# A change to a kernel

A Trainium2 kernel in raw Bass. Each change is traced through the code before it is run; then its result is given, and at the end why.

## The inputs

From the reference program:

~~~python
D_MODEL = 1024
BATCH = 1
SEQ = 512
DEPTH = 2
HEAD_DIM = 64
FOURIER_WIDTH = D_MODEL // 4
FOURIER_CH = HEAD_DIM
N_FOURIER_GROUPS = FOURIER_WIDTH // FOURIER_CH
ATTN_WIDTH = D_MODEL // 2
N_Q_HEADS = ATTN_WIDTH // HEAD_DIM
N_KV_HEADS = 2
KV_WIDTH = N_KV_HEADS * HEAD_DIM
MEM_WIDTH = D_MODEL // 4
N_MEM_HEADS = MEM_WIDTH // HEAD_DIM
N_MEM = 256
MIX_WIDTH = FOURIER_WIDTH + ATTN_WIDTH + MEM_WIDTH
IN_WIDTH = FOURIER_WIDTH + ATTN_WIDTH + 2 * KV_WIDTH + MEM_WIDTH
WINDOW = 128
BLOCK = 128
ROPE_THETA = 10000.0
D_FF = -(-8 * D_MODEL // (3 * 256)) * 256
EPS = 1e-6
NEG_INF = -1e30
D_FF_2 = 2816
NORM_EPS = 1e-6
LRU_WIDTH = 512
LRU_HEADS = 8
LRU_HEAD_DIM = LRU_WIDTH // LRU_HEADS
LRU_CONV_WIDTH = 4
LRU_C = 8.0
MLA_HEADS = 8
QK_NOPE_DIM = 64
QK_ROPE_DIM = 32
V_HEAD_DIM = 64
Q_LORA_RANK = 384
KV_LORA_RANK = 256
Q_BLOCK = 128
CONV_CH = 512
CONV_WIDTH = 31
N_BRANCH = 3
IN_A = 2 * LRU_WIDTH
IN_B = Q_LORA_RANK + KV_LORA_RANK + QK_ROPE_DIM
def setup_inputs(seed=0):
    out = dict(first_inputs(seed))
    for name, value in second_inputs(seed + 1).items():
        if name != "x":
            out[name + "_2"] = value
    return out
def setup_inputs(seed=0):
    import zlib
    import numpy as np
    out = dict(_drawn_inputs(seed))
    spreads = {}
    factors = {'sink': 8.0,
     'ffn1_norm_2': 8.0,
     'mix_norm_2': 4.463,
     'lru_conv_b_2': 2.886,
     'lru_b_gate_2': 25.369,
     'q_norm_2': 8.0,
     'kv_norm_2': 8.0,
     'conv_dw_b_2': 20.977,
     'conv_ln_g_2': 64.0,
     'conv_ln_b_2': 64.0,
     'conv_b_out_2': 47.665,
     'ffn2_norm_2': 8.0,
     'final_norm_2': 21.48,
     'b_in_2': 2.826}
    for name, (base, spread) in spreads.items():
        noise = np.random.default_rng([zlib.crc32(name.encode()), seed]).standard_normal(out[name].shape)
        drawn = base * np.exp(spread * noise) if base else spread * noise
        out[name] = __import__('jax').numpy.asarray(drawn.astype(out[name].dtype))
    for name, factor in factors.items():
        out[name] = (out[name] * factor).astype(out[name].dtype)
    return out
~~~

## The kernel

This version passes the check below. Parts that the changes do not touch are left out, as marked.

~~~python
from contextlib import ExitStack
import numpy as np
import concourse.bass as bass
from concourse import mybir
F32 = mybir.dt.float32
F32R = mybir.dt.float32r
I32 = mybir.dt.int32
ALU = mybir.AluOpType
ACT = mybir.ActivationFunctionType
P = 128
DEPTH = 2
SEQ = 512
D = 1024
DC = D // P
TC = SEQ // P
# ... lines 16 to 90 left out
    before = np.where(i[None, :] >= i[:, None], 0.0, MASKED)
# ... lines 92 to 119 left out
    def one(self, name, by=1):
        self.n[name] = self.n.get(name, 0) + by
        return by
# ... lines 123 to 127 left out
    def next(self, name, by=1):
        self.one(name, by)
        return self.now(name)
# ... lines 131 to 153 left out
SEVEN_ORDER = [(v - (name == "P3"), name) for v in range(N_SEVEN + 1)
               for name in ("P1", "P7", "P3", "P6", "P4", "P2", "P5")
               if (v < N_SEVEN or name == "P3") and (v or name != "P3")]
SEVEN_AT = {key: n + 1 for n, key in enumerate(SEVEN_ORDER)}
N_PRODUCTS = len(SEVEN_ORDER)
COPY_AT = {key: n + 1 for n, key in enumerate(key for key in SEVEN_ORDER if key[1] not in ("P4", "P2"))}
LAST_USE = ("P1", "P1", "P7", "P7", "P6", "P6", "P4", "P4", "P2", "P5", "P3")
# ... lines 161 to 167 left out
def two_blocks(nc, t, out):
# ... lines 169 to 230 left out
    X_SUMS = {"B11": 1, "T3": 3, "T2": 5, "B12": 6, "T4": 7, "B21": 8, "T1": 9, "B22": 10}
    X_FORMS = {"B11": (seven_x[:, 0, :], seven_x[:, 1, :]), "T3": (seven_x[:, 2, :], seven_x[:, 3, :]),
               "T2": (seven_x[:, 4, :], seven_x[:, 5, :]), "T4": (seven_x[:, 6, :], seven_x[:, 7, :]),
# ... lines 234 to 238 left out
    def w_form(name, v, slot):
        if name in ("A11", "A12", "S3", "S2"):
            at = ("A11", "A12", "S3", "S2").index(name) * QUAD
            return w_hi[:, slot, at:at + QUAD], w_lo[:, slot, at:at + QUAD]
        if v == 0:
            at = ("S1", "S4", "A22").index(name)
# ... lines 245 to 247 left out
    def w_sum(name, v, slot):
        if name in ("S3", "S2"):
            at = ("S3", "S2").index(name) * QUAD + 2 * QUAD
            return w_sums[:, slot, at:at + QUAD]
        at = ("S1", "S4").index(name)
# ... lines 253 to 257 left out
    def x_sum(name):
        return x_sums[:, X_SUMS[name], :]
# ... lines 260 to 323 left out
            for b in range(TC):
                first, end = max(b - 1, 0), min(b + 2, TC)
                rows = []
                for r in range(4):
                    half, chunk = (r // 2) * HEAD, 2 * kv + r % 2
                    rows.append((q[half:half + HEAD, chunk, b * P:(b + 1) * P],
                                 k[half:half + HEAD, kv, first * P:end * P]))
                vs = [[v[:, j, kv * HEAD:(kv + 1) * HEAD]] * 2 for j in range(first, end)]
                quads.append(dict(rows=rows, n=(end - first) * P, vs=vs, sink=4 * kv,
                                  mask=c1["window"][:, (first - b + 1) * P:(end - b + 1) * P],
                                  out=y_mix[:, 2 + 2 * kv:4 + 2 * kv, b * P:(b + 1) * P]))
        return quads
    def memory_quads(q, k, v):
        quads = []
        for pair in range(MEM_HEADS // 2):
            for c in range(2):
                rows = []
                for r in range(4):
                    half, b = (r // 2) * HEAD, 2 * c + r % 2
                    rows.append((q[half:half + HEAD, pair, b * P:(b + 1) * P], k[half:half + HEAD, pair, :]))
                vs = [[v[:, j, h * HEAD:(h + 1) * HEAD] for h in (2 * pair, 2 * pair + 1)] for j in range(MEM // P)]
                quads.append(dict(rows=rows, n=MEM, vs=vs, sink=None, mask=causal[:, 0:MEM],
                                  out=y_mix[:, 6 + pair, 2 * c * P:2 * (c + 1) * P].rearrange("p (t e) -> p t e", t=2)))
        return quads
    def mla_row(r):
        return slice(r * (r + 1) // 2 * P, (r + 1) * (r + 2) // 2 * P)
    stack = ExitStack()
    with stack:
        G = [stack.enter_context(nc.psum_tensor(f"products{i}", [P, 2, SEQ], F32)) for i in range(2)]
        B4, B5, B6, B7 = (stack.enter_context(nc.psum_tensor(f"small{i}", [P, SEQ], F32)) for i in range(4))
        sems = {}
        def sem(name):
            sems[name] = stack.enter_context(nc.semaphore(name))
            return sems[name]
        raw_loaded = [sem("raw_loaded0"), sem("raw_loaded1")]
        hi_ready = sem("hi_ready")
        lo_ready = sem("lo_ready")
        piece_done = sem("piece_done")
        read_out = [sem("read_out0"), sem("read_out1")]
        consts_loaded, x_loaded, rows_zeroed = sem("consts_loaded"), sem("x_loaded"), sem("rows_zeroed")
        rows_loaded, pos_loaded, turned = sem("rows_loaded"), sem("pos_loaded"), sem("turned")
        turn_copied, angle, table = sem("turn_copied"), sem("angle"), sem("table")
        soft_in, soft_exp, setup_done = sem("soft_in"), sem("soft_exp"), sem("setup_done")
        sin_done = sem("sin_done")
        x_ready = sem("x_ready")
        src_ready = sem("src_ready")
        ah_ready, al_ready = sem("ah_ready"), sem("al_ready")
        sq_ready, sq_used = sem("sq_ready"), sem("sq_used")
        totals_ready = sem("totals_ready")
        sum_ready = sem("sum_ready")
        pow_asked, pow_done = sem("pow_asked"), sem("pow_done")
        diag_ready = sem("diag_ready")
        root_asked, root_done = sem("root_asked"), sem("root_done")
        dve_step, act_step, pool_step = sem("dve_step"), sem("act_step"), sem("pool_step")
        silu_ready, h_ready, hh_ready, hl_ready = (sem(n) for n in ("silu_ready", "h_ready", "hh_ready", "hl_ready"))
        half_ready, half_hi, half_lo = sem("half_ready"), sem("half_hi"), sem("half_lo")
        seven_done, part_copied = sem("seven_done"), sem("part_copied")
        sums_ready, form_hi, form_lo = sem("sums_ready"), sem("form_hi"), sem("form_lo")
        c11_ready, c21_ready, c22_ready = sem("c11_ready"), sem("c21_ready"), sem("c22_ready")
        y_copied = sem("y_copied")
        mem_loaded, c1_loaded, wf_zeroed, wf_loaded, dft_loaded = (
            sem(n) for n in ("mem_loaded", "c1_loaded", "wf_zeroed", "wf_loaded", "dft_loaded"))
        rot_ready, rot_used, rope_ready = sem("rot_ready"), sem("rot_used"), sem("rope_ready")
        swap_ready, swap_copied = sem("swap_ready"), sem("swap_copied")
        four_ready, four_copied = sem("four_ready"), sem("four_copied")
        s_ready, m_ready, e_ready, p_ready = (sem(n) for n in ("s_ready", "m_ready", "e_ready", "p_ready"))
        t_ready, pt_ready, o_ready, o_used = (sem(n) for n in ("t_ready", "pt_ready", "o_ready", "o_used"))
        fill_done, fill_read = sem("fill_done"), sem("fill_read")
        gate_zeroed, gate_loaded = sem("gate_zeroed"), sem("gate_loaded")
        branch_ready = sem("branch_ready")
        bias_done, xa_ready = sem("bias_done"), sem("xa_ready")
        gates_ready, sig_ready, e2_ready, v_ready = (sem(n) for n in ("gates_ready", "sig_ready", "e2_ready", "v_ready"))
        conv_done, mean_ready, centred, ln_ready = (sem(n) for n in ("conv_done", "mean_ready", "centred", "ln_ready"))
        gate_ready, merged_ready = sem("gate_ready"), sem("merged_ready")
        final_ready, tok_copied, stored = sem("final_ready"), sem("tok_copied"), sem("stored")
        Tally.carrier = sem("wait_carrier")
        row_loads = row_copies(t, rows, columns)
        n_setup_loads = 5
        block = stack.enter_context(nc.Block())
        def col(name, l, c, last=P):
            first, step = columns[name]
            return params[0:last, l * step + first + c:l * step + first + c + 1]
        row_order = (3, 2, 1, 0)
        score_banks = [B4[:], B5[:], B6[:], B7[:]]
        fill_bank, out_bank = G[0][:, 0, :], G[0][:, 1, :]
        window = window_quads(qT, kT, v_tok)
        quads = window + memory_quads(zmT, kmT, vm_tok)
        last_window = len(window)
        def turned_quad(n):
            return X[:, n % 2, :]
        def turn_bank(n):
            return G[1][:, n % 2, :]
        mix_squares = [tile[:, i, :] for tile, n in ((kT, 2), (qT, 4), (zmT, 2)) for i in range(n)]
        mix_order = sum(GROUPS, ())
        n_early = len(mix_order) - len(GROUPS[-1])
        mla_turned = [X[:, 2, :], X[:, 3, :]]
        mla_out = [G[0][:, 0, :], G[0][:, 1, :]]
        conv_squares = [glu[:, i, :] for i in range(LC)]
        lru_tanh, lru_square = (lru_tmp[:, 0, :], lru_tmp[:, 1, :]), (lru_tmp[:, 2, :], rs_b[:])
        rank_squares = [craw_sq[:, i, :] for i in range(5)]
        N_PAIRS = FC // 2
        SEVEN_TOTALS = {"seven_done": N_PRODUCTS, "part_copied": len(COPY_AT), "sums_ready": 2 * N_SEVEN,
                        "form_hi": 4 * N_SEVEN, "form_lo": 3 * N_SEVEN, "c11_ready": N_SEVEN, "c21_ready": N_SEVEN,
                        "c22_ready": N_SEVEN, "silu_ready": N_PAIRS, "h_ready": N_PAIRS}
        def z_bank(pair):
            return G[pair][:, 0, 0:HALF]
        def y_bank(pair):
            return G[pair][:, 1, 0:HALF]
        def w_bank(pair):
            return (B4, B5)[pair][:, 0:HALF]
        def gate_tiles(v):
            if v < 2:
# ... lines 436 to 523 left out
        def _(pe):
# ... lines 525 to 530 left out
            def piece(blocks, first=True, last=True, n=SEQ, fresh=None, hooks=None, signals=True, into=0, ends=False,
# ... lines 532 to 539 left out
                for b, k in order:
                    m, terms = blocks[b]
                    at, hi, lo = terms[k]
# ... lines 543 to 548 left out
                    for q, (w, x) in enumerate(((w_hi, hi), (w_hi, lo), (w_lo, hi))):
# ... lines 550 to 556 left out
            def tall(nk, width, hi, lo, k0=0, blocks=2, **how):
                piece([(P, [(k * width + b * P, hi[:, k0 + k, :], lo[:, k0 + k, :]) for k in range(nk)])
                       for b in range(blocks)], **how)
            def full(fresh=None, blocks=2, hi=a_hi, lo=a_lo, n=SEQ, hooks=None, **how):
                take_unit()
                tall(DC, blocks * P, hi, lo, blocks=blocks, fresh=fresh, n=n, hooks=hooks, **how)
            def sum_channels(n=SEQ):
                pe.wait_ge(sq_used, c.now("sq_used"))
                for i in range(n // P):
                    mm = pe.matmul(B7[:, i:i + 1], X[:, 1, i * P:(i + 1) * P], ones[:, 0:1], start=True, stop=True)
                mm.then_inc(sum_ready, 1)
            def sum_groups(totals, columns=B7[:]):
                pe.wait_ge(totals_ready, c.next("totals_ready"))
                for g, total in enumerate(totals):
                    for i in range(TC):
                        at = g * TC + i
                        mm = pe.matmul(columns[:, at:at + 1], total[:, i * P:(i + 1) * P], ones[:, 0:1], start=True, stop=True)
                mm.then_inc(sum_ready, 1)
            def spread_groups(totals, banks):
                for bank, total in zip(banks, totals):
                    pe.wait_ge(diag_ready, c.next("diag_ready"))
                    pe.matmul(bank, ones[:], total, start=True, stop=True).then_inc(sum_ready, 1)
            def spread(n=SEQ):
                pe.wait_ge(diag_ready, c.next("diag_ready"))
                pe.matmul(B7[:, 0:n], ones[:], X[:, 1, 0:n], start=True, stop=True).then_inc(sum_ready, 1)
            def seven():
                at = {name: c.now(name) for name in SEVEN_TOTALS}
                halves = c.now("half_lo")
                first_unit, first_group = c.unit, c.group
                for v, name in SEVEN_ORDER:
                    slot, pair = (first_unit + v) % 2, (first_group + v) % 2
                    if name == "P1":
                        w, x, out, starts = "A11", "B11", z_bank(pair), True
                        pe.wait_ge(form_lo, at["form_lo"] + 3 * v + 1)
                        if v < 2:
                            pe.wait_ge(read_out[pair], c.now(f"read_out{pair}") + 1)
                        else:
                            pe.wait_ge(part_copied, at["part_copied"] + COPY_AT[v - 2, "P3"])
                    elif name == "P7":
                        w, x, out, starts = "S3", "T3", y_bank(pair), True
                        pe.wait_ge(form_lo, at["form_lo"] + 3 * v + 2)
                        if v >= 2:
                            pe.wait_ge(c21_ready, at["c21_ready"] + v - 1)
                    elif name == "P6":
                        w, x, out, starts = "S2", "T2", z_bank(pair), False
                        pe.wait_ge(part_copied, at["part_copied"] + COPY_AT[v, "P1"])
                    elif name == "P4":
                        w, x, out, starts = "A22", "T4", y_bank(pair), False
                        pe.wait_ge(part_copied, at["part_copied"] + COPY_AT[v, "P7"])
                        pe.wait_ge(lo_ready, c.next("lo_ready"))
                        c.unit += 1
                    elif name == "P2":
                        w, x, out, starts = "A12", "B21", w_bank(pair), True
                        if v >= 2:
                            pe.wait_ge(c11_ready, at["c11_ready"] + v - 1)
                    elif name == "P5":
                        w, x, out, starts = "S1", "T1", z_bank(pair), False
                        pe.wait_ge(form_lo, at["form_lo"] + 3 * v + 3)
                        pe.wait_ge(part_copied, at["part_copied"] + COPY_AT[v, "P6"])
                    else:
                        w, x, out, starts = "S4", "B22", z_bank(pair), False
                        pe.wait_ge(part_copied, at["part_copied"] + COPY_AT[v, "P5"])
                    if v == 0:
                        pe.wait_ge(half_lo, halves + ("P1", "P7", "P6", "P4", "P2", "P5", "P3").index(name) + 1)
                    (wh, wl), (xh, xl) = w_form(w, v, slot), X_FORMS[x]
                    for k in range(4):
                        cut, part = slice(k * P, (k + 1) * P), slice(k * HALF, (k + 1) * HALF)
                        for q, (ww, xx) in enumerate(((wh, xh), (wh, xl), (wl, xh))):
                            mm = pe.matmul(out, ww[:, cut], xx[:, part], start=starts and k == 0 and q == 0,
                                           stop=name in ("P2", "P3", "P4") and k == 3 and q == 2, skip_group_check=True)
                    mm.then_inc(seven_done, 1)
                pe.wait_ge(part_copied, at["part_copied"] + COPY_AT[N_SEVEN - 2, "P3"])
                pe.wait_ge(c21_ready, at["c21_ready"] + N_SEVEN)
                for name in SEVEN_TOTALS:
                    c.one(name, SEVEN_TOTALS[name])
                c.one("half_lo", 7)
            def sums_beside(early=False):
                c.one("sq_used", DC)
                return {(0, 0): sum_channels, (1, 0): spread} if early else {(0, 6): sum_channels, (1, 5): spread}
            def ffn(post_norm, early=False):
                full(fresh="al_ready")
                full(hooks=sums_beside(early))
                for _ in range(2 * N_PLAIN - 2):
                    full()
                seven()
                pairs = c.now("hl_ready")
                c.one("hl_ready", FC // 2)
                for _ in c.turns(pe, 0, 2, PER_TURN["ffn_out"], "ffn_out"):
                    for j in range(2):
                        for k0, nk in ((0, 8), (8, 8), (16, 6)):
                            take_unit()
                            tall(nk, 2 * P, h_hi, h_lo, k0=k0, first=k0 == 0, last=k0 == 16, pairs=pairs + k0 // 2)
                if post_norm:
                    c.one("sq_used", DC)
                    sum_channels()
                    spread()
            def latent_attention():
                for i in range(MLA_HEADS + 2):
                    if i < MLA_HEADS:
                        if i:
                            pe.wait_ge(m_ready, c.next("m_ready"))
                        for r in row_order:
                            n = (r + 1) * P
                            pe.matmul(score_banks[r][:, 0:n], q_head[0:QK, i, r * P:n], kv_head[0:QK, i, 0:n],
                                      start=True, stop=True).then_inc(s_ready, 1)
                    if i >= 2:
                        h = i - 2
                        out = mla_out[h // 2 % 2][h % 2 * HEAD:(h % 2 + 1) * HEAD, :]
                        def turn(kb):
                            for r in range(kb, TC):
                                at = mla_row(r).start + kb * P
                                mm = pe.transpose(turn_bank(kb)[:, (r - kb) * P:(r - kb + 1) * P],
                                                  mla_prob[h % 3][:, at:at + P], ident[:])
                            mm.then_inc(t_ready, 1)
                        def product(kb):
                            pe.wait_ge(pt_ready, c.next("pt_ready"))
                            if kb == 0 and h % 2 == 0 and h >= 4:
                                pe.wait_ge(o_used, c.next("o_used"))
                            mm = pe.matmul(out[:, kb * P:SEQ], v_head[:, kb, h * HEAD:(h + 1) * HEAD],
                                           mla_turned[kb % 2][:, 0:(TC - kb) * P], start=kb == 0, stop=kb == TC - 1)
                            if kb == TC - 1 and h % 2:
                                mm.then_inc(o_ready, 1)
                        pe.wait_ge(p_ready, c.next("p_ready"))
                        turn(0)
                        turn(1)
                        for kb in range(TC):
                            product(kb)
                            if kb + 2 < TC:
                                turn(kb + 2)
                c.one("m_ready")
                c.one("o_used", 2)
            def all_read_out():
                for p in range(2):
# ... lines 690 to 702 left out
            for l in range(DEPTH):
# ... lines 704 to 758 left out
                def fill_tile(hi, lo, b, part, parts=2, n=SEQ):
# ... lines 760 to 766 left out
                    for k in range(part * DC // parts, (part + 1) * DC // parts):
                        for q, (w, x) in enumerate(((w_hi, hi), (w_hi, lo), (w_lo, hi))):
# ... lines 769 to 881 left out
            for l in range(DEPTH):
# ... lines 883 to 953 left out
                def four(at, width, hi, lo):
                    return (P, [(at + k * width, hi[:, k, :], lo[:, k, :]) for k in range(LC)])
# ... lines 956 to 1003 left out
        def _(act):
# ... lines 1005 to 1054 left out
            def seven():
                at = {name: c.now(name) for name in SEVEN_TOTALS}
                halves = c.now("half_ready")
                c.one("half_ready", 4)
                def half_high(name):
                    act.activation(X_FORMS[name][0], x_sum(name), ACT.Copy).then_inc(half_hi, 1)
                def high_aa(v):
# ... lines 1062 to 1064 left out
                    if v >= 2:
                        act.wait_ge(seven_done, at["seven_done"] + SEVEN_AT[v - 2, "P2"])
# ... lines 1067 to 1072 left out
                def high_a22(v):
                    s = (c.split - 1) % 2
                    if v >= 2:
                        act.wait_ge(seven_done, at["seven_done"] + SEVEN_AT[v - 1, "P4"])
# ... lines 1077 to 1084 left out
                for i in range(N_PLAIN):
# ... lines 1086 to 1092 left out
                    if i == 0:
                        unit_done()
                        for n, name in enumerate(("B11", "T3", "T2", "T4")):
                            act.wait_ge(half_ready, halves + n + 1)
# ... lines 1097 to 1106 left out
                for v in range(N_SEVEN + 2):
# ... lines 1108 to 1112 left out
                    if 1 <= v <= N_SEVEN:
                        copied(v - 1, "P5", out_quarter(v - 1, 1, 1), z_bank(1 - pair))
                    if v < N_SEVEN - 1:
                        high_aa(v + 1)
                    elif last:
                        act.wait_ge(seven_done, at["seven_done"] + SEVEN_AT[v - 1, "P2"])
                        split_hi()
                    if v < N_SEVEN:
                        if v and v % 2 == 0:
                            act.wait_ge(h_ready, at["h_ready"] + max(N_PLAIN, v // 2))
                        copied(v, "P1", out_quarter(v, 0, 0), z_bank(pair))
                    if v == 0:
                        copied(v, "P7", p7_tile(v), y_bank(pair))
# ... lines 1126 to 1128 left out
                    if 0 < v < N_SEVEN:
                        if v >= 2:
                            act.wait_ge(c22_ready, at["c22_ready"] + v - 1)
                        copied(v, "P7", p7_tile(v), y_bank(pair))
                    if 1 <= v <= N_SEVEN:
                        copied(v - 1, "P3", out_quarter(v - 1, 0, 1), z_bank(1 - pair))
                        if v % 2:
                            for ready in (c11_ready, c21_ready, c22_ready):
                                act.wait_ge(ready, at[ready.name] + v)
                            act.wait_ge(part_copied, at["part_copied"] + COPY_AT[v - 1, "P3"])
                            act.activation(gate_tiles(v - 1), gate_tiles(v - 1), ACT.Silu).then_inc(silu_ready, 1)
                    if v < N_SEVEN:
                        copied(v, "P6", out_quarter(v, 1, 0), z_bank(pair))
# ... lines 1142 to 1144 left out
                    if v == N_SEVEN:
                        high_of_h(3)
                        act.wait_ge(seven_done, at["seven_done"] + SEVEN_AT[N_SEVEN - 1, "P2"])
# ... lines 1148 to 1447 left out
        def _(dve):
# ... lines 1449 to 1453 left out
            def split_lo():
# ... lines 1455 to 1458 left out
                dve.tensor_tensor(w_lo[:, s, :], raw[:, s, :], w_hi[:, s, :].bitcast(F32), ALU.subtract).then_inc(lo_ready, 1)
# ... lines 1460 to 1497 left out
            def lows_of_x(i, gain, l):
                dve.wait_ge(ah_ready, c.next("ah_ready"))
                dve.scalar_tensor_tensor(a_lo[:, i, :], xT[:, i, :], col(gain, l, i), a_hi[:, i, :].bitcast(F32),
                                         ALU.mult, ALU.subtract).then_inc(al_ready, c.one("al_ready"))
# ... lines 1502 to 1505 left out
            def low_of(dst, full, hi, signal):
                dve.wait_ge(ah_ready, c.next("ah_ready"))
                dve.tensor_tensor(dst, full, hi.bitcast(F32), ALU.subtract).then_inc(sems[signal], 1)
# ... lines 1509 to 1575 left out
            def seven(gain, l):
                at = {name: c.now(name) for name in SEVEN_TOTALS}
                def halves(first, slots, signals):
                    for k in range(4):
# ... lines 1580 to 1583 left out
                        if signals and k == 3:
                            made.then_inc(half_ready, c.one("half_ready"))
                        else:
                            stepped(made)
                def half_low(name):
                    dve.wait_ge(half_hi, c.next("half_hi"))
                    hi, lo = X_FORMS[name]
                    dve.tensor_tensor(lo, x_sum(name), hi.bitcast(F32), ALU.subtract).then_inc(half_lo, c.one("half_lo"))
                def first_sums(v):
# ... lines 1593 to 1595 left out
                    if v >= 2:
                        dve.wait_ge(seven_done, at["seven_done"] + SEVEN_AT[v - 2, "P6"])
                    s3, s2 = (quads_of(w_sum(name, v, s)) for name in ("S3", "S2"))
                    stepped(dve.tensor_tensor(s3, quarter(s, A11), quarter(s, A21), ALU.subtract))
                    settled()
                    dve.tensor_tensor(s2, quarter(s, A22), s3, ALU.subtract).then_inc(sums_ready, 1)
                def other_sums(v):
                    s = (c.split - 1) % 2
                    if v >= 2:
                        dve.wait_ge(seven_done, at["seven_done"] + SEVEN_AT[v - 2, "P3"])
                    s2, s4, s1 = (quads_of(w_sum(name, v, s)) for name in ("S2", "S4", "S1"))
                    dve.wait_ge(sums_ready, at["sums_ready"] + 2 * v + 1)
                    stepped(dve.tensor_tensor(s4, quarter(s, A12), s2, ALU.subtract))
                    dve.tensor_tensor(s1, quarter(s, A21), quarter(s, A22), ALU.add).then_inc(sums_ready, 1)
                def low_aa(v):
                    s = (c.split - 1) % 2
                    hi, lo = w_forms("AA", v, s)
                    whole = raw[:, s, :].rearrange("p (k b n) -> p k b n", b=2, n=P)[:, :, 0, :]
                    dve.wait_ge(form_hi, at["form_hi"] + 4 * v + 1)
                    if v >= 2:
                        dve.wait_ge(seven_done, at["seven_done"] + SEVEN_AT[v - 2, "P2"])
                    dve.tensor_tensor(quads_of(lo), whole, quads_of(hi).bitcast(F32), ALU.subtract).then_inc(form_lo, 1)
                def low_sums(name, v, n):
                    s = (c.split - 1) % 2
                    hi, lo = w_forms(name, v, s)
                    dve.wait_ge(form_hi, at["form_hi"] + 4 * v + n)
                    dve.wait_ge(sums_ready, at["sums_ready"] + 2 * v + 2)
                    settled()
                    dve.tensor_tensor(lo, w_pair_sum(name, v, s), hi.bitcast(F32), ALU.subtract).then_inc(form_lo, 1)
                def low_a22(v):
                    s = (c.split - 1) % 2
                    hi, lo = w_form("A22", v, s)
                    dve.wait_ge(form_hi, at["form_hi"] + 4 * v + 4)
                    if v >= 2:
                        dve.wait_ge(seven_done, at["seven_done"] + SEVEN_AT[v - 1, "P4"])
                    dve.tensor_tensor(quads_of(lo), quarter(s, A22), quads_of(hi).bitcast(F32), ALU.subtract).then_inc(lo_ready, 1)
                def with_p7(v):
                    dve.wait_ge(part_copied, at["part_copied"] + COPY_AT[v, "P5"])
                    out = out_quarter(v, 1, 1)
                    dve.tensor_tensor(out, out, p7_tile(v), ALU.add).then_inc(c22_ready, 1)
                def with_p4(v, pair):
                    dve.wait_ge(part_copied, at["part_copied"] + COPY_AT[v, "P6"])
                    dve.wait_ge(seven_done, at["seven_done"] + SEVEN_AT[v, "P4"])
                    out = out_quarter(v, 1, 0)
                    dve.tensor_tensor(out, out, y_bank(pair), ALU.add).then_inc(c21_ready, 1)
                def with_p2(v, pair):
                    dve.wait_ge(seven_done, at["seven_done"] + SEVEN_AT[v, "P2"])
                    out = out_quarter(v, 0, 0)
                    dve.tensor_tensor(out, out, w_bank(pair), ALU.add).then_inc(c11_ready, 1)
                def gated(v):
                    dve.wait_ge(silu_ready, at["silu_ready"] + N_PLAIN + v // 2 + 1)
                    dve.wait_ge(part_copied, at["part_copied"] + COPY_AT[v, "P3"])
                    for ready in (c11_ready, c21_ready, c22_ready):
                        dve.wait_ge(ready, at[ready.name] + v + 1)
                    dve.tensor_tensor(up_tiles(v), up_tiles(v), gate_tiles(v), ALU.mult).then_inc(h_ready, 1)
                def low_of_h(p):
                    dve.wait_ge(hh_ready, c.next("hh_ready"))
                    two = slice(2 * p, 2 * p + 2)
                    dve.tensor_tensor(h_lo[:, two, :], h_full[:, two, :], h_hi[:, two, :].bitcast(F32),
# ... lines 1655 to 1662 stand in the diff
                    if i == 0:
                        halves(0, (1, 6), True)
                        halves(4, (8, 10), False)
                    else:
                        first_sums(0)
                        other_sums(0)
                        low_aa(0)
                        low_sums("SS", 0, 2)
                        low_sums("S1S4", 0, 3)
                        low_a22(0)
                    piece()
                    p = group()
                    scaled(X[:, 2:4, :], p, rs)
                    dve.wait_ge(silu_ready, at["silu_ready"] + i + 1)
                    dve.wait_ge(read_out[p], c.now(f"read_out{p}"))
                    dve.tensor_tensor(h_full[:, 2 * i:2 * i + 2, :], X[:, 2:4, :], X[:, 0:2, :], ALU.mult).then_inc(h_ready, 1)
                    if i == 0:
                        split_lo()
                        settled()
                        dve.wait_ge(half_ready, c.now("half_ready"))
                        stepped(dve.tensor_tensor(x_sum("T1"), x_sum("B12"), x_sum("B11"), ALU.subtract))
                        dve.tensor_tensor(x_sum("T3"), x_sum("B22"), x_sum("B12"), ALU.subtract).then_inc(half_ready, c.one("half_ready"))
                        settled()
                        dve.tensor_tensor(x_sum("T2"), x_sum("B22"), x_sum("T1"), ALU.subtract).then_inc(
                            half_ready, c.one("half_ready"))
                        dve.wait_ge(half_ready, c.now("half_ready"))
                        dve.tensor_tensor(x_sum("T4"), x_sum("B21"), x_sum("T2"), ALU.subtract).then_inc(
                            half_ready, c.one("half_ready"))
                half_low("B21")
                half_low("T1")
                first = c.group
                for v in range(N_SEVEN):
                    pair = (first + v) % 2
                    last = v == N_SEVEN - 1
                    if last:
                        split_lo()
                    else:
                        first_sums(v + 1)
                    if v:
                        with_p7(v - 1)
                    if not last:
                        low_aa(v + 1)
                    if v == 0:
                        half_low("B22")
                    elif v % 2 == 0:
                        gated(v - 1)
                    if not last:
                        other_sums(v + 1)
                        low_sums("SS", v + 1, 2)
                    else:
                        low_of_h(0)
                    with_p4(v, pair)
                    if not last:
                        low_sums("S1S4", v + 1, 3)
# ... lines 1717 to 1880 left out
            for l in range(DEPTH):
# ... lines 1882 to 1891 left out
                for i in range(DC):
                    dve.wait_ge(ah_ready, c.next("ah_ready"))
                    dve.scalar_tensor_tensor(m_lo[:, i, :], memT[:, i, :], col("g_mem", l, i), m_hi[:, i, :].bitcast(F32),
                                             ALU.mult, ALU.subtract).then_inc(al_ready, c.one("al_ready"))
# ... lines 1896 to 1952 left out
                for i in range(len(quads) + 2):
                    if i < len(quads):
# ... lines 1955 to 1970 left out
                        else:
# ... lines 1972 to 1975 left out
                            negated = dve.tensor_tensor(stats[:, 2, four], stats[:, 3, four], below, ALU.subtract)
# ... lines 1977 to 2188 left out
                    settled()
                for j in range(0, DC // 2, 2):
                    for half in range(2):
                        piece()
                        dve.wait_ge(hl_ready, c.now("hl_ready"))
                        scaled(X[:, 2 * half:2 * half + 2, :], group(), rs)
                        split_lo()
                        if j == 0 and half == 0:
                            dve.wait_ge(sum_ready, c.next("sum_ready"))
                            dve.wait_ge(centred, c.now("centred"))
                            c.apart(dve)
                            for i in range(LC):
                                dve.tensor_tensor(conv[:, i, :], conv[:, i, :], B6[:], ALU.mult).then_inc(ln_ready, c.one("ln_ready"))
                            for i in range(LC):
                                low_of(yc_lo[:, i, :], conv[:, i, :], yc_hi[:, i, :], "branch_ready")
                    for half in range(2):
                        piece()
                        p = group()
                        gates, two = X[:, 2 * half:2 * half + 2, :], slice(2 * (j + half), 2 * (j + half) + 2)
                        dve.wait_ge(gate_ready, c.next("gate_ready"))
                        c.apart(dve)
                        for b in range(2):
                            done = dve.scalar_tensor_tensor(gates[:, b, :], G[p][:, b, :], col("conv_b_out", l, two.start + b),
                                                            gates[:, b, :], ALU.add, ALU.mult)
                        taken(done, p)
                        if half:
                            split_lo()
                        dve.wait_ge(read_out[p], c.now(f"read_out{p}"))
                        dve.tensor_tensor(gates, gates, partial[:, two, :], ALU.add).then_inc(
                            merged_ready, c.one("merged_ready"))
                        dve.wait_ge(merged_ready, c.now("merged_ready"))
                        low_of(mg_lo[:, two, :], gates, mg_hi[:, two, :], "hl_ready")
                        c.one("hl_ready")
                dve.wait_ge(hl_ready, c.now("hl_ready"))
                begin_sum()
                for j in range(4):
                    piece()
                    p = group()
                    x2 = xT[:, 2 * j:2 * j + 2, :]
                    taken(dve.tensor_tensor(x2, x2, G[p][:], ALU.add), p)
                    split_lo()
                    dve.wait_ge(read_out[p], c.now(f"read_out{p}"))
                    low_and_square((2 * j, 2 * j + 1), ("ffn2_norm", l))
                ffn("ffn2_norm", l, None, 0.5, early=True, next_gain=("ffn1_norm", l + 1) if l + 1 < DEPTH else None,
                    last=l + 1 == DEPTH)
            inverse_rms(rs, D)
            first = columns["final_norm"][0]
            for i in range(DC):
                dve.scalar_tensor_tensor(xT[:, i, :], xT[:, i, :], params[:, first + i:first + i + 1], rs[:],
                                         ALU.mult, ALU.mult).then_inc(final_ready, 1)
        @block.gpsimd
        def _(pool):
            c = Tally("gpsimd")
            def inverse_roots(*counts):
# ... lines 2243 to 2248 stand in the diff
            pool.wait_ge(x_loaded, 16)
            for l in range(DEPTH):
                pool.wait_ge(x_ready, c.next("x_ready", DC))
                c.apart(pool)
                pool.dma_start(mem_tok[:], t["mem"].rearrange("o (t p) d -> p (o t) d", p=P)).then_inc(mem_loaded, 16)
                inverse_roots(TC)
                for name, tile in c1.items():
                    at, n = CONSTS[name]
                    pool.dma_start(tile[:], t["consts"][:, at:at + n]).then_inc(c1_loaded, 16)
                pool.memset(wf[:], 0.0).then_inc(wf_zeroed, 1)
                pool.wait_ge(wf_zeroed, c.next("wf_zeroed"))
                c.apart(pool)
                for half in range(2):
                    pool.dma_start(wf[half * HEAD:(half + 1) * HEAD, :, half * HEAD:(half + 1) * HEAD],
                                   t["w_fourier"][bass.ds(l, 1), half::2].rearrange("o j c e -> c (o j) e")).then_inc(wf_loaded, 16)
                inverse_roots(MEM // P)
                pool.wait_ge(fill_done, c.next("fill_done", 4))
                c.apart(pool)
# ... lines 2267 to 2276 stand in the diff
                pool.wait_ge(gate_zeroed, c.next("gate_zeroed"))
                c.apart(pool)
                for half in range(2):
                    for i in range(2):
                        pool.dma_start(
                            gate_w[half * HEAD:(half + 1) * HEAD, :, i, half * HEAD:(half + 1) * HEAD],
                            t["lru_w_gate_2"][bass.ds(l, 1), half::2, :, i * HEAD:(i + 1) * HEAD].rearrange("o j c e -> c (o j) e"),
# ... lines 2284 to 2289 stand in the diff
def row_copies(t, rows, columns):
    whole = {"g_pre_mix": "g_pre_mix", "g_mem": "g_mem", "g_grp": "g_grp", "g_post_mix": "g_post_mix",
             "g_pre_ffn": "g_pre_ffn", "g_post_ffn": "g_post_ffn", "ffn1_norm": "ffn1_norm_2",
             "mix_norm": "mix_norm_2", "conv4_b": "lru_conv_b_2", "lambda": "lru_lambda_2", "q_norm": "q_norm_2",
             "kv_norm": "kv_norm_2", "dw_b": "conv_dw_b_2", "ln_g": "conv_ln_g_2", "ln_b": "conv_ln_b_2",
             "conv_b_out": "conv_b_out_2", "ffn2_norm": "ffn2_norm_2"}
    biases = {"b_a": 0, "b_b": IN_B, "b_c": IN_C, "b_g": IN_G}
    counts = dict(PARAM_ROWS, dw_w=CONV_TAPS * LC)
    out = []
    for name, n in counts.items():
        first, step = columns[name]
        if name != "dw_w":
            dst = rows[first % P:first % P + DEPTH * n, first // P, :]
        if name in whole:
            out.append((dst, t[whole[name]].rearrange("l (c p) -> (l c) p", p=P)))
            continue
        if name == "conv4_w":
            out.append((dst, t["lru_conv_w_2"].rearrange("l k (c p) -> (l k c) p", p=P)))
            continue
        if name == "final_norm":
            out.append((dst, t["final_norm_2"].rearrange("(c p) -> c p", p=P)))
            continue
        for l in range(DEPTH):
            at = first + l * step
            dst = rows[at % P:at % P + n, at // P, :]
            if name in biases:
                src = t["b_in_2"][l, biases[name]:biases[name] + n * P].rearrange("(c p) -> c p", p=P)
            elif name == "b_kpe":
                dst = dst[:, 0:QK]
                src = t["b_in_2"][l:l + 1, IN_C - QK:IN_C]
            elif name in ("b_r", "b_i"):
                half = HEAD * (name == "b_i")
                dst = dst.rearrange("c (t e) -> c t e", t=2)
                src = t["lru_b_gate_2"][l, :, half:half + HEAD].rearrange("(c t) e -> c t e", t=2)
            else:
                assert name == "dw_w"
                src = t["conv_dw_w_2"][l].rearrange("k (c p) -> (k c) p", p=P)
            out.append((dst, src))
    return out
_INS = ["x", "mem", "positions", "w_in", "w_fourier", "w_mem_kv", "w_out", "w_ffn_in", "w_ffn_out", "sink",
        "g_pre_mix", "g_mem", "g_grp", "g_post_mix", "g_pre_ffn", "g_post_ffn",
        "positions_2", "ffn1_norm_2", "ffn1_w1_2", "ffn1_w2_2", "mix_norm_2", "w_in_2", "b_in_2", "lru_conv_w_2",
        "lru_conv_b_2", "lru_w_gate_2", "lru_b_gate_2", "lru_lambda_2", "lru_w_out_2", "q_norm_2", "w_uq_2",
        "kv_norm_2", "w_ukv_2", "mla_w_o_2", "conv_dw_w_2", "conv_dw_b_2", "conv_ln_g_2", "conv_ln_b_2",
        "conv_w_out_2", "conv_b_out_2", "w_out_2", "ffn2_norm_2", "ffn2_w1_2", "ffn2_w2_2", "final_norm_2"]
def kernel(**inputs):
    import concourse.bacc as _bacc
    from concourse.bass_utils import run_bass_kernel_spmd as _run
    nc = _bacc.Bacc("TRN2", target_bir_lowering=False, num_devices=1)
    arrays, t = {}, {}
    for name in _INS:
        arrays[f"in_{name}"] = np.ascontiguousarray(inputs[name])
    arrays["in_consts"] = constants()
# ... lines 2343 to 2349 left out
~~~

## The check

Each version is built for the chip and then run in the instruction-level simulator with its race detector on. The run must end, and the outputs must be finite and agree with the reference within bounds. A version can fail by a data race, a semaphore race, a deadlock, NaN or inf, wrong values, a read of memory that it has not written, or a refusal by the build. The simulator fills memory that was never written with NaN and refuses most reads of bytes that still belong to an earlier tile. The race detector takes semaphore waits and drains, with what follows from them, as order. Queue order serves between TensorE's matmuls and transposes, except in the row-tile case below; on another engine it does not order a compute instruction's write after an earlier compute instruction's read, whatever the distance. It also counts as data races, when nothing orders them, two engines on one PSUM bank and 32-partition quadrant, reads included; two matmuls from different row tiles of one tiling mode into one bank and quadrant; and two Pool instructions in which different Q7 cores both read or both write the same 16 partitions, the cores being counted from each operand's start partition. A wait on an engine's compute instruction covers its earlier compute instructions. Most reads of SBUF or PSUM bytes last written under another tensor's name are refused, padding included.

## Change 1, to the kernel above

~~~diff
--- before.py
+++ after.py
@@ -1655,8 +1655,8 @@
                                       ALU.subtract).then_inc(hl_ready, c.one("hl_ready"))
                 for i in range(N_PLAIN):
                     if i:
-                        for name in ("B11", "T3", "T2", "T4"):
-                            half_low(name)
+                        c.one("half_hi", 4)
+                        c.one("half_lo", 4)
                     if i:
                         piece()
                     scaled(X[:, 0:2, :], group(), rs)
@@ -2243,6 +2243,12 @@
                 for n in counts:
                     pool.wait_ge(pow_asked, c.next("pow_asked"))
                     pool.tensor_tensor(mean_sq[:, 0:n], mean_sq[:, 0:n], minus_half[:, 0:n], ALU.pow).then_inc(pow_done, 1)
+            def half_lows():
+                for name in ("B11", "T3", "T2", "T4"):
+                    hi, lo = X_FORMS[name]
+                    pool.wait_ge(half_hi, c.next("half_hi"))
+                    pool.tensor_tensor(lo, x_sum(name), hi.bitcast(F32), ALU.subtract).then_inc(half_lo, 1)
+                c.one("half_hi", 3)
             pool.memset(minus_half[:], -0.5).then_inc(pool_step, 1)
             pool.memset(mean_sq[:], 1.0).then_inc(pool_step, 1)
             pool.wait_ge(pool_step, 2)
@@ -2267,10 +2273,13 @@
                 pool.dma_start(dft[:], t["dft"].rearrange("(t p) i n -> p t i n", p=P)).then_inc(dft_loaded, 16)
                 c.one("fill_done", 4)
                 c.one("x_ready", DC)
-                inverse_roots(2 * TC, TC, TC, TC, TC)
+                inverse_roots(2 * TC, TC, TC, TC)
+                half_lows()
+                inverse_roots(TC)
             c.one("piece_done", 2 * 23)
             for l in range(DEPTH):
                 inverse_roots(TC)
+                half_lows()
                 pool.wait_ge(piece_done, c.next("piece_done", 16))
                 c.apart(pool)
                 pool.memset(gate_w[:], 0.0).then_inc(gate_zeroed, 1)
@@ -2284,6 +2293,7 @@
                         ).then_inc(gate_loaded, 16)
                 c.one("piece_done", 80 - 16)
                 inverse_roots(TC, 2 * TC, TC, TC)
+                half_lows()
             inverse_roots(TC)
     if Tally.wrong:
         raise ValueError(sorted({w[:3] for w in Tally.wrong}))
~~~

### Trace

1. The hunks in order.
- Hunk 1 (DVE `seven`): the four `half_low` calls for `B11`, `T3`, `T2`, `T4` at `i` = 1 become `c.one("half_hi", 4)` and `c.one("half_lo", 4)`. It touches the lo halves in `seven_x`, the reads of `x_sums`, and the semaphores `half_hi` and `half_lo`.
- Hunk 2 (Pool): new `half_lows()`, with four waits on `half_hi`, four subtractions and four `half_lo` increments, then a tally step of 3.
- Hunk 3 (Pool, both layer loops): `half_lows()` goes before the last `inverse_roots(TC)` of the first block, and after the first `inverse_roots(TC)` of the second block.
- Hunk 4 (Pool): `half_lows()` goes after `inverse_roots(TC, 2 * TC, TC, TC)`.

2. Hunk 1, counts. How many times did the removed loop run? PE's `ffn` calls `full` 2 + (2 * N_PLAIN - 2) times, and the DVE loop is `for i in range(N_PLAIN)` with the body under `if i:`. PE steps `c.one("half_lo", 7)` per `seven`, and DVE had 4 names per nonzero `i` plus `B21`, `T1`, `B22`. So 4 * (N_PLAIN - 1) + 3 = 7 and N_PLAIN = 2. The body ran once, at `i` = 1. The new tally steps of 4 and 4 happen once too. DVE's next wait, in `half_low("B21")`, is then for base + 5 of `half_hi`, as before. The DVE count closes.

3. Hunk 2, counts. For base H of `half_hi`, Pool waits for H+1, H+2, H+3, H+4 through `c.next("half_hi")`, then adds 3, which gives H+7. ACT increments once per `half_high`, seven forms per `seven`. For the second `seven` Pool starts at H = 7 and waits for 8 to 11. The totals agree.

4. Hunk 2, operands. Are they legal on Pool? `lo` and `hi` lie in `seven_x` and `x_sum` in `x_sums`. Neither is one of the PSUM tensors `G` and `B4` to `B7`. The Trainium skill bars Pool from PSUM, and lists `tensor_tensor` as an operation it runs. The declarations of `seven_x` and `x_sums` are left out, so their dtypes are not checked further. Pool uses the same subtraction and the same `hi.bitcast(F32)` as DVE did.

5. Hunk 2, the sources. Is `x_sum(name)` complete when Pool reads it? ACT runs `act.wait_ge(half_ready, halves + n + 1)` for the nth of `B11`, `T3`, `T2`, `T4`, and its `half_high` increments `half_hi` after reading the same sum. Pool waits on that increment. For T4: DVE writes `x_sum("T4")` and increments `half_ready` (4th), ACT waits for halves + 4, `half_hi` reaches H+4, and Pool reads. The read of `hi` is ordered by the same increment. This closes for all four.

6. Hunks 3 and 4, placement. Can Pool block the `pow` chain? In PE's `ffn`, `sums_beside` puts `sum_channels` and `spread` in the second `full`, so the pre-norm root is asked for before the DVE `scaled(..., rs)` at `i` = 0. The halves follow from there. In the first block the remaining `inverse_roots(TC)` after `half_lows()` serves the post norm, which PE sums after `ffn_out` under `if post_norm:`. In the second block `inverse_roots(TC)` serves the first ffn, then come the halves, then `piece_done` + 16, then the later roots with ffn2's root last, then its halves. Each `half_lows()` waits only on ACT's forms of the ffn whose root was just served, so no cycle appears. A deadlock is not seen.

7. Does the delayed `gate_w` memset matter? It now comes after `half_lows()` but still behind `pool.wait_ge(piece_done, c.next("piece_done", 16))`. It can only be later, and its consumers wait on `gate_loaded`. This closes.

8. The increments of `half_lo`. Before the change all seven came from DVE: B11, T3, T2, T4, B21, T1, B22 in one queue. Now Pool increments for the first four and DVE for the last three. PE's wait at `v == 0` is `pe.wait_ge(half_lo, halves + (...).index(name) + 1)`: 1 for P1 (`B11`), 2 for P7 (`T3`), 3 for P6 (`T2`), 4 for P4 (`T4`), 5 for P2 (`B21`), 6 for P5 (`T1`), 7 for P3 (`B22`). Each value stands for one named half only if the increments come in that order. Is Pool's fourth ordered before DVE's first?

9. DVE's path to `half_low("B21")`. After `i` = 1 the queue reaches `dve.wait_ge(half_hi, c.next("half_hi"))` with H+5. That count is ACT's. Nothing there names `half_lo` or a Pool semaphore. The DVE steps before it (`first_sums(0)`, `piece()`, `scaled`, the `silu_ready` and `read_out` waits) follow ACT, PE, the loads and DVE's own work. In PE's printed `ffn`, the first wait on `half_lo` is inside `seven()`, after the plain units, so PE's plain products do not carry Pool's completion either. The root Pool served for this ffn precedes its `half_lows()` and orders only Pool's earlier work. Some ACT lines between the first four forms and the last three are left out; the printed ones show no wait on `half_lo`, and the forms need no lo half.

10. A concrete schedule. ACT finishes six of its forms and `half_hi` reaches H+6, while Pool is still on its `B11` subtraction. DVE computes the lows of `B21` and `T1`, and `half_lo` goes from L to L+2. PE's P1 wait for L+1 passes, and P1's `(wh, xl)` product reads `X_FORMS["B11"][1]` while Pool writes it. P7's wait for L+2 passes as well, with `T3` not yet written by Pool. In the opposite direction, L+5 can be four Pool increments plus one of DVE. L+1 is therefore met by Pool's `B11` in one order and by DVE's `B21` in another.

11. Is it excused at some value? Only L+7 requires all seven, at P3, after P1 to P5 have been issued. The engines are unsynchronized by the Trainium skill's overview, so Pool's head start in time is not an order. The same pattern stands in all six ffn calls.

12. Remaining place: reuse of `x_sums` by DVE in the next ffn, after Pool's reads. PE waits for L+7 at P3, which needs all of Pool's increments, and DVE follows later `seven_done` values. This closes.

13. Weighing. Counts, placement and sources close. The fault is `half_lo`, which has two unordered incrementing engines and intermediate waits that either can satisfy. The unordered read of the `B11` low half by PE is its consequence. The ambiguous wait comes first, so the forecast is a semaphore race, with a data race on `seven_x` as second choice. In plain simulated time Pool probably goes first and the values would be right.

Verdict before the run: it fails with a semaphore race (chance of passing: 8 in 100).

### Result

The version failed with a data race.

~~~text
RaceCondition: Single-core race (core 0)
READ(x_sums_93) without proper synchronization with prior op WRITE(seven_x_85) which is Pool instruction #27, but this READ is only synchronized with Pool instructions through #26.
Prior Instruction I-33782 :  PL TensorTensor wait:S[half_hi]>=1 out=[dt.float32r@seven_x_85_set+1024:[[11264, 128], [1, 1024]]] in=[dt.float32@x_sums_93_set+1024:[[11264, 128], [1, 1024]], dt.float32@seven_x_85_set:[[11264, 128], [1, 1024]]] op=AluOpType.subtract  update:S[half_lo]++1
Current Instruction I-26598 : DVE TensorTensor wait:S[half_ready]>=1 out=[dt.float32@x_sums_93_set+9216:[[11264, 128], [1, 1024]]] in=[dt.float32@x_sums_93_set+6144:[[11264, 128], [1, 1024]], dt.float32@x_sums_93_set+1024:[[11264, 128], [1, 1024]]] op=AluOpType.subtract  update:S[dve_step]++1
~~~

## Trying a fix

DVE reads x_sums at 6144 and 1024 and writes 9216: slots 6, 1 and 9, hence T1 = B12 - B11. Pool's B11 subtraction, instruction #27, writes seven_x at 1024. The two names share bytes: the low of B11 is seven_x slot 1, where X_SUMS puts the sum. The added half_lows waits only for half_hi >= 1, while DVE forms T1 later, so Pool can destroy B11 first. T2, slot 5, has the same slip: T4 still reads it. ACT's fourth form waits for half_ready + 4, after all these DVE reads, so Pool must wait for four half_hi before its first write. Separately, steps 8 to 10 hold: DVE's half_lo increments need ordering after Pool's four, so DVE must wait before B21.

~~~diff
--- before.py
+++ after.py
@@ -1689,4 +1689,5 @@
                         dve.tensor_tensor(x_sum("T4"), x_sum("B21"), x_sum("T2"), ALU.subtract).then_inc(
                             half_ready, c.one("half_ready"))
+                dve.wait_ge(half_lo, c.now("half_lo"))
                 half_low("B21")
                 half_low("T1")
@@ -2245,7 +2246,7 @@
                     pool.tensor_tensor(mean_sq[:, 0:n], mean_sq[:, 0:n], minus_half[:, 0:n], ALU.pow).then_inc(pow_done, 1)
             def half_lows():
+                pool.wait_ge(half_hi, c.next("half_hi", 4))
                 for name in ("B11", "T3", "T2", "T4"):
                     hi, lo = X_FORMS[name]
-                    pool.wait_ge(half_hi, c.next("half_hi"))
                     pool.tensor_tensor(lo, x_sum(name), hi.bitcast(F32), ALU.subtract).then_inc(half_lo, 1)
                 c.one("half_hi", 3)
~~~

The fourth half_hi carries DVE's T1 and T4 reads to Pool. The tally still moves 4 + 3 = 7. DVE waits for base + 4 of half_lo, so its last three increments follow Pool's, and PE's values keep their meaning. Pool's four need only ACT forms that follow DVE's plain unit 0, so no cycle is visible. The remaining risk is a left-out use of the shared bytes or a hidden tally rule; passing is likely. Chance of passing: 84 in 100.

The patched version passed the check.

The pass bears out the order from the fourth `half_hi` increment; the patched version was not run on a chip. The patch cures the fault. It gives up the overlap of Pool's early subtractions with ACT's later forms. "Pool must wait for four half_hi" is too strong: the fourth `half_ready` also follows these DVE reads. DVE's `half_lo` wait was not tested alone, so its need is not proven by a run.

## Why change 1 failed

An operation that overwrites its source in place has to be ordered after every other read that needs the old value, not only after its writer. Before the change, DVE's own `half_low` calls at `i` = 1 stood behind those reads in DVE's queue, and DVE's wait for the third `half_ready` covered T1's read of B11. The printed lines show no wait that covered T4's read of T2. A chip could be harmed: the Trainium skill's overview calls the engines unsynchronized, and an early Pool write gives T1 a low half in place of B11.

The trace in hindsight. Step 5 asked only whether the sum was complete before Pool read it, and closed. It did not ask who still reads the sum after Pool's write. Step 12 called reuse in the next ffn the remaining place, and so passed over DVE's reads in the same ffn. Step 4 named `seven_x` and `x_sums` and did not ask whether they share bytes. The declarations are not printed, but `X_SUMS` gives B11, T3, T2, T4 exactly their low slots in `X_FORMS`, and leaves 0, 2, 4 free. That should have raised the question of in-place storage.

Step 13 says that the sources close and that the ambiguous wait comes first. The reported read is DVE's at `i` = 0, ahead of PE's wait for P1. Its guess that the values would probably be right is not supported either: the message has Pool's write as the prior operation.

Steps 8 to 10 hold and describe a separate fault. Here an increment that a wait did not count is safe only when it is ordered after that wait or after the increments counted, and the printed lines order DVE's first two after neither. No run reported this fault. In the patched version DVE waits for Pool's four increments of `half_lo` before its own first one.

To carry over. When an operation moves to another engine, check every other reader that needs the old value of the bytes it overwrites, as well as its own sources, and compare slot numbers of differently named tensors for in-place storage.
